# Semaphore accounting in the expert loop (credited waits, a renamed gather semaphore) and per-buffer store semaphores in the combine stage

A Trainium2 kernel in raw Bass, reviewed for correctness before it was run.

## The reference

~~~python
import jax
import jax.numpy as jnp
from jax import lax
import numpy as np
D_MODEL = 1024
BATCH = 1
SEQ = 1024
DEPTH = 1
N_META = 16
CHUNK = 64
N_PAD = CHUNK - N_META
EPS = 1e-6
HG_HEADS = 4
HG_EXPAND = 128
HG_VDIM = 128
HG_FDIM = HG_HEADS * HG_EXPAND
HG_WIDTH = HG_HEADS * HG_VDIM
ML_HEADS = 4
ML_QKDIM = 64
ML_VDIM = 128
ML_WIDTH = ML_HEADS * ML_VDIM
ML_CONV = 4
N_BRANCH = 2
IN_SPLITS = (
    HG_FDIM,
    2 * HG_FDIM,
    2 * HG_FDIM + HG_WIDTH,
    2 * HG_FDIM + 2 * HG_WIDTH,
    2 * HG_FDIM + 2 * HG_WIDTH + ML_WIDTH,
    2 * HG_FDIM + 2 * HG_WIDTH + 2 * ML_WIDTH,
    2 * HG_FDIM + 2 * HG_WIDTH + 2 * ML_WIDTH + 2 * ML_HEADS,
)
IN_TOTAL = IN_SPLITS[-1] + N_BRANCH * D_MODEL
N_EXPERTS = 32
TOP_K = 4
D_FF = 1024
SWIGLU_LIMIT = 7.0
SWIGLU_ALPHA = 1.702
MOE_BLOCK = 128
kernel_name = 'hybrid_hgrn2_mlstm_moe'
def _rms(x):
    xf = x.astype(jnp.float32)
    y = xf * lax.rsqrt(jnp.mean(xf * xf, axis=-1, keepdims=True) + EPS)
    return y.astype(x.dtype)
def rmsnorm(x, w):
    return _rms(x) * w
def head_rmsnorm(o, w):
    b, t, h, d = o.shape
    return _rms(o).reshape(b, t, h * d) * w
def to_chunks(a):
    b, t = a.shape[:2]
    a = a.reshape((b, t // CHUNK, CHUNK) + a.shape[2:])
    perm = (1, 0, 3, 2) + tuple(range(4, a.ndim))
    return a.transpose(perm)
def from_chunks(o):
    nc, b, h, l, d = o.shape
    return o.transpose(1, 0, 3, 2, 4).reshape(b, nc * l, h, d)
def causal_depthwise_conv(u, w, bias):
    c = u.shape[-1]
    y = lax.conv_general_dilated(
        u, w[:, None, :].astype(u.dtype), window_strides=(1,),
        padding=[(ML_CONV - 1, 0)], dimension_numbers=('NWC', 'WIO', 'NWC'),
        feature_group_count=c)
    return y + bias
def hgrn2_chunkwise(q, k, v, log_f):
    f32 = jnp.float32
    qc, kc, vc, gc = (to_chunks(a.astype(f32)) for a in (q, k, v, log_f))
    cum = jnp.cumsum(gc, axis=-2)
    causal = jnp.tril(jnp.ones((CHUNK, CHUNK), bool))[:, :, None]
    def step(state, inp):
        q_, k_, v_, b_ = inp
        diff = b_[..., :, None, :] - b_[..., None, :, :]
        decay = jnp.exp(jnp.where(causal, diff, -jnp.inf))
        scores = jnp.einsum('bhtd,bhsd,bhtsd->bhts', q_, k_, decay)
        o = (jnp.einsum('bhts,bhsv->bhtv', scores, v_)
             + jnp.einsum('bhtd,bhdv->bhtv', q_ * jnp.exp(b_), state))
        b_last = b_[..., -1:, :]
        new_state = (jnp.exp(b_last[..., 0, :])[..., None] * state
                     + jnp.einsum('bhsd,bhsv->bhdv', k_ * jnp.exp(b_last - b_), v_))
        return new_state, o
    bsz, _, heads, dk = q.shape
    state0 = jnp.zeros((bsz, heads, dk, v.shape[-1]), f32)
    _, o = lax.scan(step, state0, (qc, kc, vc, cum))
    return from_chunks(o)
def mlstm_chunkwise(q, k, v, log_i, log_f):
    f32 = jnp.float32
    dk = q.shape[-1]
    qc, kc, vc = (to_chunks(a.astype(f32)) for a in (q * (dk ** -0.5), k, v))
    ic, fc = (to_chunks(a.astype(f32)) for a in (log_i, log_f))
    cum = jnp.cumsum(fc, axis=-1)
    causal = jnp.tril(jnp.ones((CHUNK, CHUNK), bool))
    def step(carry, inp):
        s, n, m = carry
        q_, k_, v_, li, b_ = inp
        d = jnp.where(causal, b_[..., :, None] - b_[..., None, :] + li[..., None, :], -jnp.inf)
        a = b_ + m[..., None]
        m_t = jnp.maximum(a, jnp.max(d, axis=-1))
        w_intra = jnp.exp(d - m_t[..., None])
        w_inter = jnp.exp(a - m_t)
        qk = jnp.einsum('bhtd,bhsd->bhts', q_, k_) * w_intra
        num = (jnp.einsum('bhts,bhsv->bhtv', qk, v_)
               + w_inter[..., None] * jnp.einsum('bhtd,bhdv->bhtv', q_, s))
        den = jnp.sum(qk, axis=-1) + w_inter * jnp.einsum('bhtd,bhd->bht', q_, n)
        h = num / jnp.maximum(jnp.abs(den), jnp.exp(-m_t))[..., None]
        g_last = b_[..., -1]
        e = g_last[..., None] - b_ + li
        m_new = jnp.maximum(g_last + m, jnp.max(e, axis=-1))
        w_s = jnp.exp(e - m_new[..., None])
        w_p = jnp.exp(g_last + m - m_new)
        s_new = w_p[..., None, None] * s + jnp.einsum('bhs,bhsd,bhsv->bhdv', w_s, k_, v_)
        n_new = w_p[..., None] * n + jnp.einsum('bhs,bhsd->bhd', w_s, k_)
        return (s_new, n_new, m_new), h
    bsz, _, heads, _ = q.shape
    carry0 = (jnp.zeros((bsz, heads, dk, v.shape[-1]), f32),
              jnp.zeros((bsz, heads, dk), f32),
              jnp.zeros((bsz, heads), f32))
    _, h = lax.scan(step, carry0, (qc, kc, vc, ic, cum))
    return from_chunks(h)
def moe_ffn(xn, router_w, router_b, w_gu, b_gu, w_dn, b_dn):
    bsz, t, d = xn.shape
    n_tok = bsz * t
    xt = xn.reshape(n_tok, d)
    logits = (xt @ router_w + router_b).astype(jnp.float32)
    top_v, top_e = lax.top_k(logits, TOP_K)
    gate_w = jax.nn.softmax(top_v, axis=-1)
    n_assign = n_tok * TOP_K
    e_flat = top_e.reshape(n_assign).astype(jnp.int32)
    tok_flat = jnp.arange(n_assign, dtype=jnp.int32) // TOP_K
    w_flat = gate_w.reshape(n_assign)
    order = jnp.argsort(e_flat)
    e_sorted = e_flat[order]
    tok_sorted = tok_flat[order]
    w_sorted = w_flat[order]
    counts = jnp.bincount(e_flat, length=N_EXPERTS).astype(jnp.int32)
    starts = jnp.cumsum(counts) - counts
    padded = ((counts + MOE_BLOCK - 1) // MOE_BLOCK) * MOE_BLOCK
    pend = jnp.cumsum(padded)
    pstart = pend - padded
    dest = pstart[e_sorted] + (jnp.arange(n_assign, dtype=jnp.int32) - starts[e_sorted])
    n_blocks = -(-n_assign // MOE_BLOCK) + N_EXPERTS
    n_rows = n_blocks * MOE_BLOCK
    row_tok = jnp.full((n_rows,), n_tok, jnp.int32).at[dest].set(tok_sorted)
    row_w = jnp.zeros((n_rows,), jnp.float32).at[dest].set(w_sorted)
    block_e = jnp.minimum(
        jnp.searchsorted(pend, jnp.arange(n_blocks, dtype=jnp.int32) * MOE_BLOCK, side='right'),
        N_EXPERTS - 1)
    x_pad = jnp.concatenate([xt, jnp.zeros((1, d), xt.dtype)], axis=0)
    xb = x_pad[row_tok].reshape(n_blocks, MOE_BLOCK, d)
    def expert_block(args):
        xblk, e = args
        gu = xblk @ w_gu[e] + b_gu[e]
        gate = jnp.minimum(gu[:, 0::2], SWIGLU_LIMIT)
        up = jnp.clip(gu[:, 1::2], -SWIGLU_LIMIT, SWIGLU_LIMIT)
        act = (up + 1.0) * gate * jax.nn.sigmoid(SWIGLU_ALPHA * gate)
        return act @ w_dn[e] + b_dn[e]
    yb = lax.map(expert_block, (xb, block_e)).reshape(n_rows, d)
    y = jnp.zeros((n_tok + 1, d), jnp.float32).at[row_tok].add(
        yb.astype(jnp.float32) * row_w[:, None])
    return y[:n_tok].reshape(bsz, t, d).astype(xn.dtype)
def setup_inputs(seed: int = 0) -> dict:
    key = jax.random.key(seed)
    ks = jax.random.split(key, 32)
    f32 = jnp.float32
    def nrm(k, shape, scale):
        return jax.random.normal(k, shape, f32) * scale
    def gain(k, shape):
        return 1.0 + 0.02 * jax.random.normal(k, shape, f32)
    ml_gate_b = jnp.concatenate([
        nrm(ks[10], (DEPTH, ML_HEADS), 0.1),
        jnp.linspace(3.0, 6.0, ML_HEADS, dtype=f32)[None, :] + nrm(ks[11], (DEPTH, ML_HEADS), 0.1),
    ], axis=-1)
    return {
        'x': nrm(ks[0], (BATCH, SEQ, D_MODEL), 1.0),
        'meta_tokens': nrm(ks[1], (N_META, D_MODEL), 1.0),
        'hg_lb_logits': nrm(ks[2], (DEPTH + 1, HG_FDIM), 0.5),
        'norm_mix': gain(ks[3], (DEPTH, D_MODEL)),
        'w_in': nrm(ks[4], (DEPTH, D_MODEL, IN_TOTAL), D_MODEL ** -0.5),
        'hg_norm': gain(ks[5], (DEPTH, HG_WIDTH)),
        'ml_conv_w': nrm(ks[6], (DEPTH, ML_CONV, ML_WIDTH), ML_CONV ** -0.5),
        'ml_conv_b': nrm(ks[7], (DEPTH, ML_WIDTH), 0.01),
        'ml_wq': nrm(ks[8], (DEPTH, ML_HEADS, ML_VDIM, ML_QKDIM), ML_VDIM ** -0.5),
        'ml_wk': nrm(ks[9], (DEPTH, ML_HEADS, ML_VDIM, ML_QKDIM), ML_VDIM ** -0.5),
        'ml_wv': nrm(ks[12], (DEPTH, ML_HEADS, ML_VDIM, ML_VDIM), ML_VDIM ** -0.5),
        'ml_gate_b': ml_gate_b,
        'ml_norm': gain(ks[13], (DEPTH, ML_WIDTH)),
        'ml_skip': gain(ks[14], (DEPTH, ML_WIDTH)),
        'w_branch_hg': nrm(ks[15], (DEPTH, HG_WIDTH, D_MODEL), HG_WIDTH ** -0.5),
        'w_branch_ml': nrm(ks[16], (DEPTH, ML_WIDTH, D_MODEL), ML_WIDTH ** -0.5),
        'w_out': nrm(ks[17], (DEPTH, D_MODEL, D_MODEL), D_MODEL ** -0.5),
        'norm_ffn': gain(ks[18], (DEPTH, D_MODEL)),
        'router_w': nrm(ks[19], (DEPTH, D_MODEL, N_EXPERTS), D_MODEL ** -0.5),
        'router_b': nrm(ks[20], (DEPTH, N_EXPERTS), 0.01),
        'exp_w_gu': nrm(ks[21], (DEPTH, N_EXPERTS, D_MODEL, 2 * D_FF), D_MODEL ** -0.5),
        'exp_b_gu': nrm(ks[22], (DEPTH, N_EXPERTS, 2 * D_FF), 0.01),
        'exp_w_down': nrm(ks[23], (DEPTH, N_EXPERTS, D_FF, D_MODEL), D_FF ** -0.5),
        'exp_b_down': nrm(ks[24], (DEPTH, N_EXPERTS, D_MODEL), 0.01),
        'norm_final': gain(ks[25], (D_MODEL,)),
    }
def reference(x, meta_tokens, hg_lb_logits, norm_mix, w_in, hg_norm, ml_conv_w, ml_conv_b,
              ml_wq, ml_wk, ml_wv, ml_gate_b, ml_norm, ml_skip, w_branch_hg, w_branch_ml,
              w_out, norm_ffn, router_w, router_b, exp_w_gu, exp_b_gu, exp_w_down,
              exp_b_down, norm_final):
    f32 = jnp.float32
    bsz = x.shape[0]
    dt = x.dtype
    h = jnp.concatenate([
        jnp.zeros((bsz, N_PAD, D_MODEL), dt),
        jnp.broadcast_to(meta_tokens.astype(dt)[None], (bsz, N_META, D_MODEL)),
        x,
    ], axis=1)
    t = h.shape[1]
    valid = (jnp.arange(t) >= N_PAD)[None, :, None]
    lower_bounds = jnp.cumsum(jax.nn.softmax(hg_lb_logits.astype(f32), axis=0), axis=0)
    for l in range(DEPTH):
        xn = rmsnorm(h, norm_mix[l])
        proj = xn @ w_in[l]
        hq, hf, hi, hg, mm, mo, mif, gates = jnp.split(proj, IN_SPLITS, axis=-1)
        lb = lower_bounds[l]
        f = lb + (1.0 - lb) * jax.nn.sigmoid(hf.astype(f32))
        f = jnp.where(valid, f, 1.0)
        q_h = jax.nn.silu(hq).reshape(bsz, t, HG_HEADS, HG_EXPAND)
        k_h = (1.0 - f).reshape(bsz, t, HG_HEADS, HG_EXPAND)
        logf_h = jnp.log(f).reshape(bsz, t, HG_HEADS, HG_EXPAND)
        v_h = hi.reshape(bsz, t, HG_HEADS, HG_VDIM)
        o_h = hgrn2_chunkwise(q_h, k_h, v_h, logf_h).astype(dt)
        y_hg = head_rmsnorm(o_h, hg_norm[l]) * jax.nn.silu(hg)
        mm = jnp.where(valid, mm, 0.0)
        c = jax.nn.silu(causal_depthwise_conv(mm, ml_conv_w[l], ml_conv_b[l]))
        ch = c.reshape(bsz, t, ML_HEADS, ML_VDIM)
        mh = mm.reshape(bsz, t, ML_HEADS, ML_VDIM)
        q_m = jnp.einsum('bthc,hcd->bthd', ch, ml_wq[l])
        k_m = jnp.einsum('bthc,hcd->bthd', ch, ml_wk[l])
        v_m = jnp.einsum('bthc,hcd->bthd', mh, ml_wv[l])
        gi, gf = jnp.split(mif.astype(f32) + ml_gate_b[l].astype(f32), 2, axis=-1)
        log_i = jnp.where(valid, gi, -jnp.inf)
        log_fm = jnp.where(valid, jax.nn.log_sigmoid(gf), 0.0)
        o_m = mlstm_chunkwise(q_m, k_m, v_m, log_i, log_fm).astype(dt)
        y_ml = (head_rmsnorm(o_m, ml_norm[l]) + ml_skip[l] * c) * jax.nn.sigmoid(mo)
        g = jax.nn.sigmoid(gates).reshape(bsz, t, N_BRANCH, D_MODEL)
        merged = g[:, :, 0] * (y_hg @ w_branch_hg[l]) + g[:, :, 1] * (y_ml @ w_branch_ml[l])
        h = h + merged @ w_out[l]
        ffn_out = moe_ffn(rmsnorm(h[:, N_PAD:], norm_ffn[l]), router_w[l], router_b[l],
                          exp_w_gu[l], exp_b_gu[l], exp_w_down[l], exp_b_down[l])
        h = h.at[:, N_PAD:].add(ffn_out)
    return rmsnorm(h[:, N_PAD + N_META:], norm_final)
_drawn_inputs = setup_inputs
def setup_inputs(seed=0):
    import zlib
    import numpy as np
    out = dict(_drawn_inputs(seed))
    spreads = {}
    factors = {'ml_conv_b': 3.103,
     'ml_skip': 3.923,
     'exp_b_gu': 8.0,
     'exp_b_down': 8.0,
     'norm_final': 2.801}
    for name, (base, spread) in spreads.items():
        noise = np.random.default_rng([zlib.crc32(name.encode()), seed]).standard_normal(out[name].shape)
        drawn = base * np.exp(spread * noise) if base else spread * noise
        out[name] = jnp.asarray(drawn.astype(out[name].dtype))
    for name, factor in factors.items():
        out[name] = (out[name] * factor).astype(out[name].dtype)
    return out
~~~

## The kernel before

This version passed the check below.

Parts that the change does not touch are left out, as marked.

~~~python
import numpy as np
import concourse.bass as bass
from concourse import mybir
from contextlib import ExitStack
F32 = mybir.dt.float32
I32 = mybir.dt.int32
U32 = mybir.dt.uint32
ALU = mybir.AluOpType
ACT = mybir.ActivationFunctionType
AX = mybir.AxisListType
P = 128
D = 1024
KD = D // P
META, SEQ = 16, 1024
CH = 128
NCH = 3
SPAN = NCH * CH
NSPAN = 3
ROWS = NSPAN * SPAN
LEAD = ROWS - SEQ
PAD = LEAD - META
H = 4
W = 512
QK = 64
SUB = 16
NSUB = CH // SUB
EPS = 1e-6
NEG = -1e30
BIG = 1e34
E = 32
TOPK = 4
FF = 1024
CAP = 1024
NT = SEQ // P
MAIN, TAIL = 160, 64
TAB = E * CAP + 256
LIMIT, ALPHA = 7.0, 1.702
NOROW = 1 << 20
WC = 256
NRING = 4
C_HQ, C_HF, C_HI, C_HG, C_MM, C_MO, C_IF, C_G0 = 0, 512, 1024, 1536, 2048, 2560, 3072, 3080
C_G1 = C_G0 + D
class Events:
    def __init__(self, nc, ctx):
        self.nc, self.ctx, self.made = nc, ctx, {}
    def __call__(self, name):
        if name not in self.made:
            self.made[name] = self.ctx.enter_context(self.nc.semaphore(name))
        return self.made[name]
class Banks:
    def __init__(self, nbanks):
        self.n, self.at, self.jobs, self.count, self.owner = nbanks, 0, {}, {"A": 0, "D": 0}, {}
        self.total = 0
    def add(self, name, engine, width=1):
        at = self.at if self.at + width <= self.n else 0
        before = [self.owner[b] for b in range(at, at + width) if b in self.owner]
        waits = {}
        for e, c in before:
            waits[e] = max(waits.get(e, 0), c)
        self.count[engine] += 1
        self.total += 1
        for b in range(at, at + width):
            self.owner[b] = (engine, self.count[engine])
        self.at = at + width
        self.jobs[name] = (at, self.total, waits, engine)
    def bank(self, name):
        return self.jobs[name][0]
# ... lines 68 to 135 left out
def build(nc, ins, out, dbg=None):
    with ExitStack() as top:
        ev = Events(nc, top)
        def dram(name, shape, dt=F32):
            return nc.dram_tensor(name, shape, dt, kind="ExternalOutput" if dbg else "Internal").ap()
        d = {
            "h": dram("h_rows", [ROWS, D]),
            "xn": dram("xn_rows", [ROWS, D]),
            "table": dram("row_table", [TAB, 2], I32),
            "y": dram("y_rows", [TOPK * SEQ, D]),
        }
        lg = top.enter_context(nc.sbuf_tensor("lg", [P, NSPAN * NCH, E], F32))
        ident = top.enter_context(nc.sbuf_tensor("ident", [P, P], F32))
# ... lines 149 to 151 left out
def mixer(nc, ins, d, lg, ident, ev):
    with ExitStack() as ctx:
        def sb(name, shape, dt=F32):
            return ctx.enter_context(nc.sbuf_tensor(name, shape, dt))
# ... lines 156 to 168 left out
        VA = P + 2
# ... lines 170 to 199 left out
        ps = ctx.enter_context(nc.psum_tensor("ps", [P, 8, 512], F32))
# ... lines 201 to 203 left out
        J = span_jobs()
        L = weight_chunks()
# ... lines 206 to 217 left out
        SETUP = ("const", "smallw", "lbs")
# ... lines 219 to 235 left out
        ENGINES = 5
        def span_end(eng, s):
            eng.nop().then_inc(ev("span_ended"), 1)
            eng.wait_ge(ev("span_cleared"), s + 1)
            eng.nop()
        w_in = ins["w_in"].rearrange("l (k p) n -> p (l k) n", p=P)
        wbh = ins["w_branch_hg"].rearrange("l (k p) n -> p (l k) n", p=P)
        wbm = ins["w_branch_ml"].rearrange("l (k p) n -> p (l k) n", p=P)
        w_out = ins["w_out"].rearrange("l (k p) n -> p (l k) n", p=P)
        xin = ins["rows"].rearrange("(i p) n -> p i n", p=P)
        hrows = d["h"].rearrange("(i p) n -> p i n", p=P)
        nrows = d["xn"].rearrange("(i p) n -> p i n", p=P)
# ... lines 248 to 301 left out
        def _(dve):
            v = nc.vector
            seq = [0]
            def link(ins_, *also):
# ... lines 306 to 308 left out
                for name in also:
                    dve.sem_inc(ev(name), 1)
            def freed(name):
                assert J.jobs[name][3] == "D"
                dve.sem_inc(ev("D_freed"), 1)
            def ready(name):
                dve.wait_ge(ev("ps_ready"), J.ready(name))
# ... lines 316 to 321 left out
            with dve.Fori(0, NSPAN) as s:
# ... lines 323 to 337 left out
                for j in range(H):
                    link(v.tensor_scalar(conv[:, j], mmT[:, j, 0:SPAN], cw[:, 0, j:j + 1], cb[:, j:j + 1],
                                         ALU.mult, ALU.add))
                    for w in range(1, 4):
                        link(v.scalar_tensor_tensor(conv[:, j], mmT[:, j, w:w + SPAN], cw[:, w, j:j + 1],
                                                    conv[:, j], ALU.mult, ALU.add))
                    dve.sem_inc(ev("conv_lin"), 1)
                for j in range(H):
                    dve.wait_ge(ev("hf_sig"), j + 1)
                    link(v.tensor_scalar(tmp1[:, j], tmp1[:, j], oml[:, j:j + 1], lb[:, j:j + 1], ALU.mult, ALU.add))
                dve.sem_inc(ev("f_ready"), 1)
                link(v.tensor_scalar(kh[:], tmp1, -1.0, 1.0, ALU.mult, ALU.add))
                for j in range(H):
# ... lines 351 to 385 left out
                for c in range(NCH):
                    cs = slice(c * CH, (c + 1) * CH)
                    end = slice((c + 1) * CH - 1, (c + 1) * CH)
                    link(v.tensor_tensor_scan(rm[:, cs], rc[:, cs], rc[:, cs], mst[:, c:c + 1], ALU.max, ALU.max))
                    link(v.tensor_tensor(mst[:, c + 1:c + 2], rb[:, end], rm[:, end], ALU.add))
                    link(v.tensor_scalar(mneg[:, c:c + 1], rm[:, end], -1.0, None, ALU.mult))
                link(v.tensor_tensor(rb[:], rb[:], rm[:], ALU.add), "rows")
                link(v.memset(padneg[:], 0.0))
                dve.wait_ge(ev("row_exps"), 1)
                for c in range(NCH):
                    end = slice((c + 1) * CH - 1, (c + 1) * CH)
                    link(v.tensor_scalar(dwp[:, c], ident[0:H, 0:H], ra[:, end], None, ALU.mult))
                dve.sem_inc(ev("dwp"), 1)
                for i in range(NCH):
                    ready(("vm", i))
# ... lines 401 to 410 left out
                for c in range(NCH):
                    cs = slice(c * CH, (c + 1) * CH)
                    for i in range(NSUB):
                        n_s = (i + 1) * SUB
                        dve.wait_ge(ev("kexp"), c * NSUB + i + 1)
                        link(v.scalar_tensor_tensor(kdec[:, :, i, 0:n_s], kdec[:, :, i, 0:n_s], BIG,
                                                    kh[:, :, c * CH:c * CH + n_s], ALU.min, ALU.mult))
                    dve.sem_inc(ev("kdec"), 1)
                    ready(("mb", c))
                    if c:
                        dve.wait_ge(ev("ps_ready"), J.ready(("intra", c - 1)))
                    for h in range(H):
                        link(v.scalar_tensor_tensor(wgt[:, h], bank(("mb", c)).rearrange("p (h t) -> p h t", h=H)[:, h],
                                                    cols[:, c, 0, h:h + 1], mge[:], ALU.add, ALU.min))
                    dve.sem_inc(ev("wexp_arg"), 1)
                    freed(("mb", c))
                    link(v.tensor_tensor(kw[:], kt[:, c], cols[:, c, 3].rearrange("p (h o) -> p h o", o=1)
# ... lines 428 to 438 left out
                    for h in range(H):
                        link(v.scalar_tensor_tensor(sh[:, h], sh[:, h], ebl[:, h, c:c + 1],
                                                    bank(("ds", c)).rearrange("p (h t) -> p h t", h=H)[:, h],
                                                    ALU.mult, ALU.add))
                    dve.sem_inc(ev("sh_new"), 1)
                    freed(("ds", c))
                    dve.wait_ge(ev("inter_sc"), c + 1)
# ... lines 446 to 451 left out
                    for h in range(H):
                        link(v.scalar_tensor_tensor(sm[:, h, 0:P + 1], sm[:, h, 0:P + 1], wpb[:, c, h:h + 1],
                                                    two(("dm", c), QK)[:, h // 2, h % 2], ALU.mult, ALU.add))
                    dve.sem_inc(ev("sm_new"), 1)
                    freed(("dm", c))
                    den = nd[:, :, P:P + 1].rearrange("p h o -> p (h o)")
                    link(v.scalar_tensor_tensor(hs[:, 0], den, -1.0, den, ALU.mult, ALU.max))
                    link(v.tensor_tensor(hs[:, 0], hs[:, 0], cols[:, c, 2], ALU.max))
                    link(v.reciprocal(hs[:, 0], hs[:, 0]))
                    if c:
# ... lines 462 to 495 left out
                for u in range(4):
                    for i in range(NCH):
# ... lines 498 to 500 left out
                        freed(("wo", u, i))
                dve.sem_inc(ev("h_ready"), 1)
                for i in range(NCH):
                    dve.wait_ge(ev("ss2"), i + 1)
# ... lines 505 to 514 left out
        def _(act):
            a = nc.scalar
            seq = [0]
            def link(ins_, *also):
# ... lines 519 to 521 left out
                for name in also:
                    act.sem_inc(ev(name), 1)
            def freed(name):
                assert J.jobs[name][3] == "A"
                act.sem_inc(ev("A_freed"), 1)
            def ready(name):
                act.wait_ge(ev("ps_ready"), J.ready(name))
            act.wait_ge(ev("lbd"), 1)
            a.activation(lb[:], lb[:], ACT.Sigmoid, scale=-1.0).then_inc(ev("lbs"), 1)
            with act.Fori(0, NSPAN) as s:
# ... lines 532 to 585 left out
                for i in range(NCH):
                    ready(("kt", i))
                    link(a.copy(kt[:, i].rearrange("p h d -> p (h d)"), bank(("kt", i), P, H * QK)), "kt")
                    freed(("kt", i))
                act.wait_ge(ev("rows"), 1)
                for c in range(NCH):
                    cs = slice(c * CH, (c + 1) * CH)
# ... lines 593 to 649 left out
        def _(pe):
# ... lines 651 to 661 left out
            with pe.Fori(0, NSPAN) as s:
# ... lines 663 to 674 left out
                def project(name, u, jobs, kt_, rhs):
                    weights(name, u)
                    for j in range(2):
# ... lines 678 to 681 left out
                        done(last)
                def rows(name, u, jobs, lhs):
                    weights(name, u)
                    for i in range(NCH):
# ... lines 686 to 690 left out
                for name in ("mm", "hf", "hi", "hq", "hg", "mo"):
                    for u in range(2):
                        if name == "hi":
                            rows(name, u, [("hi", u, i) for i in range(NCH)], xT)
                        else:
                            project(name, u, [(name, 2 * u + j) for j in range(2)], KD, xT)
# ... lines 697 to 801 left out
                for u in range(4):
                    rows("wo", u, [("wo", u, i) for i in range(NCH)], merged)
                pe.wait_ge(ev("xn_ready"), NCH)
                for k in range(KD):
# ... lines 806 to 818 left out
        def _(sp):
# ... lines 820 to 822 left out
            with sp.Fori(0, NSPAN) as s:
# ... lines 824 to 834 left out
                sp.wait_ge(ev("rows_stored"), 32)
                sp.nop().then_inc(ev("span_ended"), 1)
                sp.wait_ge(ev("span_ended"), ENGINES * (s + 1))
                sp.nop().then_inc(ev("span_clearing"), 1)
                for name in [m for m in ev.made if m not in setup]:
                    sp.sem_clear(ev(name))
                sp.nop().then_inc(ev("span_cleared"), 1)
def from_routing(nc, ins, d, lg, ident, ev, out):
    with ExitStack() as ctx:
        def sb(name, shape, dt=F32):
            return ctx.enter_context(nc.sbuf_tensor(name, shape, dt))
# ... lines 846 to 853 left out
def routing(nc, ins, d, lg, ident, ev, dest, gw, ntail, biasT, eps2):
    with ExitStack() as ctx:
        def sb(name, shape, dt=F32):
            return ctx.enter_context(nc.sbuf_tensor(name, shape, dt))
# ... lines 858 to 871 left out
        ps = ctx.enter_context(nc.psum_tensor("rps", [P, 4, 512], F32))
# ... lines 873 to 906 left out
        def _(dve):
# ... lines 908 to 913 left out
            for i in range(NT):
                link(v.max(top[:, i], lg[:, NSPAN * NCH - NT + i]))
                link(v.max_index(topi[:, i], top[:, i], lg[:, NSPAN * NCH - NT + i]))
            link(v.tensor_copy(topf[:], topi[:]))
# ... lines 918 to 927 left out
            for i in range(NT):
                link(v.tensor_tensor(before[:, i + 1], before[:, i], chosen[:, i], ALU.add))
            dve.sem_inc(ev("chosen"), 1)
            link(v.tensor_tensor(gw[:], top[:, :, 0:TOPK], top[:, :, 0:1].broadcast_to([P, NT, TOPK]), ALU.subtract))
            dve.sem_inc(ev("gw_arg"), 1)
            dve.wait_ge(ev("gw_exp"), 1)
            link(v.tensor_reduce(wsum[:].rearrange("p t o -> p (t o)"), gw[:], AX.X, ALU.add))
            link(v.reciprocal(wsum[:], wsum[:]))
            link(v.tensor_tensor(gw[:], gw[:], wsum[:].broadcast_to([P, NT, TOPK]), ALU.mult))
            dve.wait_ge(ev("ranks"), 1)
            rank = ps[:, 0, 0:NT * E].rearrange("p (t e) -> p t e", e=E)
            link(v.tensor_tensor(before[:, 0:NT], rank, ebase[:].rearrange("p (o e) -> p o e", o=1)
                                 .broadcast_to([P, NT, E]), ALU.add))
            for k in range(TOPK):
                link(v.tensor_tensor(prod[:], hot[:, k], before[:, 0:NT], ALU.mult))
                link(v.tensor_reduce(destf[:, k], prod[:], AX.X, ALU.add))
            link(v.tensor_copy(dest[:], destf[:]))
            dve.sem_inc(ev("dest"), 1)
            link(v.tensor_copy(cntf[:, 0], ps[0:1, 1, 0:E]))
            link(v.memset(cntf[:, 1], 0.0))
            for m in range(-(-(CAP - MAIN) // TAIL)):
                link(v.scalar_tensor_tensor(cntf[:, 1], cntf[:, 0], float(MAIN + m * TAIL), cntf[:, 1],
                                            ALU.is_gt, ALU.add))
            link(v.tensor_copy(ntail[:], cntf[:, 1]))
            dve.wait_ge(ev("bias_cols"), 1)
            link(v.tensor_copy(biasT[:, 0:12].rearrange("p a e -> p (a e)"), ps[:, 2, 0:12 * E]))
            link(v.tensor_copy(biasT[:, 12:24].rearrange("p a e -> p (a e)"), ps[:, 3, 0:12 * E]))
        @block.scalar
        def _(act):
            act.wait_ge(ev("gw_arg"), 1)
            nc.scalar.activation(gw[:], gw[:], ACT.Exp).then_inc(ev("gw_exp"), 1)
        @block.tensor
        def _(pe):
            t = nc.tensor
            pe.wait_ge(ev("biases"), 32)
            gu = bgu[:].rearrange("e (j p two) -> e two j p", two=2, p=P)
            for n in range(24):
                src = gu[:, n // 8, n % 8] if n < 16 else bdn[:, (n - 16) * P:(n - 15) * P]
                last = t.transpose(ps[:, 2 + n // 12, (n % 12) * E:(n % 12 + 1) * E], src, ident[0:E, 0:E])
            last.then_inc(ev("bias_cols"), 1)
            pe.wait_ge(ev("chosen"), 1)
            pe.wait_ge(ev("r_const"), 3)
            for i in range(NT):
                o = ps[:, 0, i * E:(i + 1) * E]
                t.matmul(o, tri[:], chosen[:, i], start=True, stop=False)
                t.matmul(o, ones[:], before[:, i], start=False, stop=True)
            t.matmul(ps[:, 1, 0:E], ones[:], before[:, NT], start=True, stop=True).then_inc(ev("ranks"), 1)
def experts(nc, ins, d, ident, ev, ntail, biasT):
    with ExitStack() as ctx:
        def sb(name, shape, dt=F32):
            return ctx.enter_context(nc.sbuf_tensor(name, shape, dt))
        NGP, NDP, PC = 4, 2, 512
        wgu = sb("wgu", [P, NGP, KD, PC])
        wdn = sb("wdn", [P, NDP, KD, PC])
        REST = MAIN - P
        ids1, ids2 = sb("ids1", [P, 2], I32), sb("ids2", [REST, 2], I32)
        to1, to2 = sb("to1", [P, 1], I32), sb("to2", [REST, 1], I32)
        xg1, xg2 = sb("xg1", [P, D]), sb("xg2", [REST, D])
        xT = sb("exT", [P, KD, MAIN])
        gt, ut = sb("gt", [P, 2, MAIN]), sb("ut", [P, 2, MAIN])
        sg = sb("sg", [P, 2, MAIN])
        actT = sb("actT", [P, KD, MAIN])
        yT = sb("yT", [P, KD, MAIN])
        yr1, yr2 = sb("yr1", [P, D]), sb("yr2", [REST, D])
        bcol = sb("bcol", [P, 24])
        ps = ctx.enter_context(nc.psum_tensor("eps", [P, 8, 512], F32))
        BANKS = {"x": (0, 1), "gu": (2, 3, 4, 5), "dn": (6, 7), "yr": (1, 0)}
        PIECES = NGP + NDP
        def parts(n):
            return (P, n - P) if n > P else (n // 2, n // 2)
        def bank(kind, k):
            b = BANKS[kind]
            return b[k % len(b)]
        wgu_v = ins["exp_w_gu"].rearrange("l e (k p) n -> p (l e) k n", p=P)
        wdn_v = ins["exp_w_down"].rearrange("l e (k p) n -> p (l e) k n", p=P)
        def over_blocks(eng, name, body, each=None):
            reg = eng.alloc_register(name)
            eng.reg_mov(reg, 0)
            with eng.Fori(0, E) as e:
                if each:
                    each(e)
                more = eng.value_load(ntail[0:1, bass.ds(e, 1)], min_val=0, max_val=-(-(CAP - MAIN) // TAIL))
                with eng.If(more > 0):
                    with eng.Fori(0, more) as i:
                        body(e, TAIL, eng.snap(reg, min_val=0, max_val=512), e * CAP + MAIN + i * TAIL)
                        eng.reg_add(reg, reg, 1)
                with eng.Else():
                    eng.nop()
                body(e, MAIN, eng.snap(reg, min_val=0, max_val=512), e * CAP)
                eng.reg_add(reg, reg, 1)
            return eng.snap(reg, min_val=0, max_val=512)
        block = ctx.enter_context(nc.Block())
        @block.sync
        def _(sp):
            sp.nop().then_inc(ev("pieces_free"), PIECES)
            with sp.Fori(0, E) as e:
                for p in range(PIECES):
                    sp.wait_ge(ev("pieces_free"), e * PIECES + p + 1)
                    if p < NGP:
                        dst, src = wgu[:, p], wgu_v[:, bass.ds(e, 1), :, p * PC:(p + 1) * PC]
                    else:
                        q = p - NGP
                        dst, src = wdn[:, q], wdn_v[:, bass.ds(e, 1), :, q * PC:(q + 1) * PC]
                    sp.nop()
                    sp.dma_start(dst, src.rearrange("p o k n -> p (o k) n")).then_inc(ev(f"piece{p}"), 16)
        @block.gpsimd
        def _(pool):
            g = nc.gpsimd
            def store_rows():
                for src, to in ((yr1, to1), (yr2, to2)):
                    g.indirect_dma_start(out=d["y"], out_offset=bass.IndirectOffsetOnAxis(ap=to[:], axis=0),
                                         in_=src[:], in_offset=None, bounds_check=TOPK * SEQ - 1,
                                         oob_is_err=False).then_inc(ev("y_stored"), 16)
            def body(e, n, blk, row0):
                n1, n2 = parts(n)
                pool.wait_ge(ev("rows"), blk * 32)
                pool.nop().then_inc(ev("pool_turn"), 1)
                g.dma_start(ids1[0:n1], d["table"][bass.ds(row0, n1), :]).then_inc(ev("ids"), 16)
                g.dma_start(ids2[0:n2], d["table"][bass.ds(row0 + n1, n2), :]).then_inc(ev("ids"), 16)
                pool.wait_ge(ev("ids"), blk * 32 + 32)
                pool.wait_ge(ev("x_banks"), blk * 3)
                pool.nop().then_inc(ev("pool_turn"), 1)
                for xg, ids, m in ((xg1, ids1, n1), (xg2, ids2, n2)):
                    g.indirect_dma_start(out=xg[0:m], out_offset=None, in_=d["xn"],
                                         in_offset=bass.IndirectOffsetOnAxis(ap=ids[0:m, 0:1], axis=0))\
                        .then_inc(ev("rows"), 16)
                pool.wait_ge(ev("y_rows"), blk * 4)
                pool.nop().then_inc(ev("pool_turn"), 1)
                store_rows()
                pool.wait_ge(ev("y_stored"), blk * 32 + 32)
                pool.nop().then_inc(ev("pool_turn"), 1)
                for to, ids, m, whole in ((to1, ids1, n1, P), (to2, ids2, n2, REST)):
                    if m < whole:
                        g.memset(to[:], NOROW).then_inc(ev("to_cleared"), 1)
                        g.drain()
                    g.tensor_copy(to[0:m], ids[0:m, 1:2]).then_inc(ev("to_set"), 1)
                pool.wait_ge(ev("to_set"), blk * 2 + 4)
                pool.nop().then_inc(ev("pool_turn"), 1)
            for buf, value in ((to1, NOROW), (to2, NOROW)):
                g.memset(buf[:], value).then_inc(ev("to_set"), 1)
            for buf in (yr1, yr2):
                g.memset(buf[:], 0.0).then_inc(ev("yr_blank"), 1)
            pool.wait_ge(ev("to_set"), 2)
            pool.wait_ge(ev("yr_blank"), 2)
            total = over_blocks(pool, "pool_blk", body)
            pool.wait_ge(ev("y_rows"), total * 4)
            pool.nop().then_inc(ev("pool_turn"), 1)
            store_rows()
            pool.wait_ge(ev("y_stored"), total * 32 + 32)
            pool.nop().then_inc(ev("pool_turn"), 1)
        @block.tensor
        def _(pe):
            t = nc.tensor
            def body(e, n, blk, row0):
                n1, n2 = parts(n)
                def piece_done(name, value):
                    if n == MAIN:
                        pe.wait_ge(ev(name), value)
                        pe.sem_inc(ev("pieces_free"), 1)
                pe.wait_ge(ev("rows"), blk * 32 + 32)
                for m in range(3):
                    if m == 0:
                        pe.wait_ge(ev("y_rows"), blk * 4)
                        pe.nop().then_inc(ev("pe_turn"), 1)
                    if m == 2:
                        pe.wait_ge(ev("xT_made"), blk * 3 + 1)
                        pe.nop().then_inc(ev("pe_turn"), 1)
                    for k in range(3 * m, min(3 * m + 3, KD)):
                        o = ps[:, bank("x", m), (k % 3) * MAIN:(k % 3) * MAIN + n]
                        t.transpose(o[:, 0:n1], xg1[0:n1, k * P:(k + 1) * P], ident[0:n1, 0:n1])
                        last = t.transpose(o[:, n1:n], xg2[0:n2, k * P:(k + 1) * P], ident[0:n2, 0:n2])
                    last.then_inc(ev("x_banks"), 1)
                for jj in range(8):
                    if jj == 0:
                        pe.wait_ge(ev("xT_made"), blk * 3 + 3)
                    pe.wait_ge(ev("gu_read"), blk * 8 + jj + 1)
                    if jj % 2 == 0:
                        pe.wait_ge(ev(f"piece{jj // 2}"), e * 16 + 16)
                    for two in range(2):
                        o = ps[:, bank("gu", jj), two * 256:two * 256 + n]
                        for k in range(KD):
                            c = (jj % 2) * 256 + two
                            last = t.matmul(o, wgu[:, jj // 2, k, c:c + 255:2], xT[:, k, 0:n],
                                            start=k == 0, stop=k == KD - 1)
                    last.then_inc(ev("gu_banks"), 1)
                    if jj and jj % 2 == 0:
                        piece_done("gu_banks", blk * 8 + jj)
                for m in range(3):
                    if m == 0:
                        pe.wait_ge(ev("act_made"), blk * 8 + 8)
                    if m == 2:
                        pe.wait_ge(ev("yT_made"), blk * 3 + 1)
                    for j in range(3 * m, min(3 * m + 3, KD)):
                        if j % 4 == 0:
                            pe.wait_ge(ev(f"piece{NGP + j // 4}"), e * 16 + 16)
                        o = ps[:, bank("dn", m), (j % 3) * MAIN:(j % 3) * MAIN + n]
                        for k in range(KD):
                            last = t.matmul(o, wdn[:, j // 4, k, (j % 4) * P:(j % 4 + 1) * P], actT[:, k, 0:n],
                                            start=k == 0, stop=k == KD - 1)
                    last.then_inc(ev("dn_banks"), 1)
                    if m == 0:
                        piece_done("gu_banks", blk * 8 + 8)
                for q in range(4):
                    half, rest = q % 2, q // 2
                    if q == 0:
                        pe.wait_ge(ev("yT_made"), blk * 3 + 2)
                    if q == 1:
                        pe.wait_ge(ev("yT_made"), blk * 3 + 3)
                    if q >= 2:
                        pe.wait_ge(ev("y_rows"), blk * 4 + q - 1)
                    pe.nop().then_inc(ev("pe_turn"), 1)
                    a, z = (0, n1) if rest == 0 else (n1, n)
                    for j in range(4):
                        last = t.transpose(ps[0:z - a, bank("yr", q), j * P:(j + 1) * P],
                                           yT[:, half * 4 + j, a:z], ident[:])
                    last.then_inc(ev("yr_banks"), 1)
                    if q == 0:
                        piece_done("dn_banks", blk * 3 + 2)
                        piece_done("dn_banks", blk * 3 + 3)
            over_blocks(pe, "pe_blk", body)
        @block.vector
        def _(dve):
            v = nc.vector
            def each(e):
                v.tensor_copy(bcol[:], biasT[:, :, bass.ds(e, 1)].rearrange("p a o -> p (a o)")).then_inc(ev("bcol"), 1)
                dve.wait_ge(ev("bcol"), e + 1)
                dve.nop()
            def body(e, n, blk, row0):
                n1, n2 = parts(n)
                def finish(jj):
                    s = jj % 2
                    dve.wait_ge(ev("sg_made"), blk * 8 + jj + 1)
                    v.tensor_tensor(actT[:, jj, 0:n], ut[:, s, 0:n], sg[:, s, 0:n], ALU.mult).then_inc(ev("act_made"), 1)
                for jj in range(8):
                    s = jj % 2
                    dve.wait_ge(ev("gu_banks"), blk * 8 + jj + 1)
                    if jj != 1:
                        dve.wait_ge(ev("act_made"), blk * 8 + max(jj - 1, 0))
                    b = ps[:, bank("gu", jj)]
                    v.tensor_scalar(gt[:, s, 0:n], b[:, 0:n], bcol[:, jj:jj + 1], LIMIT, ALU.add, ALU.min)\
                        .then_inc(ev("g_made"), 1)
                    v.tensor_scalar(ut[:, s, 0:n], b[:, 256:256 + n], bcol[:, 8 + jj:9 + jj], LIMIT, ALU.add, ALU.min)\
                        .then_inc(ev("gu_read"), 1)
                    dve.wait_ge(ev("gu_read"), blk * 8 + jj + 1 + 4)
                    v.tensor_scalar(ut[:, s, 0:n], ut[:, s, 0:n], -LIMIT, 1.0, ALU.max, ALU.add)\
                        .then_inc(ev("u_made"), 1)
                    dve.wait_ge(ev("u_made"), blk * 8 + jj + 1)
                    v.tensor_tensor(ut[:, s, 0:n], ut[:, s, 0:n], gt[:, s, 0:n], ALU.mult).then_inc(ev("ug_made"), 1)
                    dve.wait_ge(ev("ug_made"), blk * 8 + jj + 1)
                    if jj:
                        finish(jj - 1)
                finish(7)
                for q in range(4):
                    half, rest = q % 2, q // 2
                    dve.wait_ge(ev("yr_banks"), blk * 4 + q + 1)
                    if q == 0:
                        dve.wait_ge(ev("y_stored"), blk * 32 + 32)
                    dst = (yr1, yr2)[rest]
                    m = (n1, n2)[rest]
                    v.tensor_copy(dst[0:m, half * 512:(half + 1) * 512], ps[0:m, bank("yr", q)]).then_inc(ev("y_rows"), 1)
            dve.nop().then_inc(ev("gu_read"), 4)
            over_blocks(dve, "dve_blk", body, each)
        @block.scalar
        def _(act):
            a = nc.scalar
            def body(e, n, blk, row0):
                n1, n2 = parts(n)
                for m in range(3):
                    act.wait_ge(ev("x_banks"), blk * 3 + m + 1)
                    w = min(3, KD - 3 * m)
                    src = ps[:, bank("x", m), 0:w * MAIN].rearrange("p (k n) -> p k n", k=w)[:, :, 0:n]
                    a.copy(xT[:, 3 * m:3 * m + w, 0:n], src).then_inc(ev("xT_made"), 1)
                for jj in range(8):
                    s = jj % 2
                    act.wait_ge(ev("g_made"), blk * 8 + jj + 1)
                    if jj >= 2:
                        act.wait_ge(ev("act_made"), blk * 8 + jj - 1)
                    a.activation(sg[:, s, 0:n], gt[:, s, 0:n], ACT.Sigmoid, scale=ALPHA).then_inc(ev("sg_made"), 1)
                for m in range(3):
                    act.wait_ge(ev("dn_banks"), blk * 3 + m + 1)
                    for j in range(3 * m, min(3 * m + 3, KD)):
                        last = a.activation(yT[:, j, 0:n], ps[:, bank("dn", m), (j % 3) * MAIN:(j % 3) * MAIN + n],
                                            ACT.Identity, bias=bcol[:, 16 + j:17 + j])
                    last.then_inc(ev("yT_made"), 1)
            over_blocks(act, "act_blk", body)
def combine(nc, ins, d, ev, dest, gw, eps2, out):
    with ExitStack() as ctx:
        def sb(name, shape, dt=F32):
            return ctx.enter_context(nc.sbuf_tensor(name, shape, dt))
        NBUF = 4
        yg = sb("yg", [P, NBUF, TOPK, D])
        acc = sb("acc", [P, NBUF, D])
        sq = sb("sq", [P, D])
        nfin = sb("nfin", [P, D])
        s2 = sb("s2", [P, NT, 2])
        block = ctx.enter_context(nc.Block())
        hrows = d["h"][LEAD:ROWS].rearrange("(i p) n -> i p n", p=P)
        yrows = d["y"].rearrange("(k i p) n -> i p k n", k=TOPK, p=P)
        orows = out.rearrange("(i p) n -> i p n", p=P)
        @block.sync
        def _(sp):
            sp.dma_start(nfin[:], ins["norm_final"].rearrange("(o n) -> o n", o=1).broadcast_to([P, D])).then_inc(ev("nfin"), 16)
            for i in range(NT):
                if i >= NBUF:
                    sp.wait_ge(ev("out_stored"), 16 * (i - NBUF + 1))
                sp.dma_start(acc[:, i % NBUF], hrows[i]).then_inc(ev(f"hl{i % NBUF}"), 16)
                sp.dma_start(yg[:, i % NBUF], yrows[i]).then_inc(ev(f"yg{i % NBUF}"), 16)
                if i >= 1:
                    sp.wait_ge(ev("final"), i)
                    sp.dma_start(orows[i - 1], acc[:, (i - 1) % NBUF]).then_inc(ev("out_stored"), 16)
            sp.wait_ge(ev("final"), NT)
            sp.dma_start(orows[NT - 1], acc[:, (NT - 1) % NBUF]).then_inc(ev("out_stored"), 16)
            sp.wait_ge(ev("out_stored"), 16 * NT)
        @block.vector
        def _(dve):
            v = nc.vector
            n = [0]
            def link(ins_):
                n[0] += 1
                ins_.then_inc(ev("c_step"), 1)
                dve.wait_ge(ev("c_step"), n[0])
            dve.wait_ge(ev("nfin"), 16)
            for i in range(NT):
                b = i % NBUF
                dve.wait_ge(ev(f"hl{b}"), 16 * (i // NBUF + 1))
                dve.wait_ge(ev(f"yg{b}"), 16 * (i // NBUF + 1))
                for k in range(TOPK):
                    link(v.scalar_tensor_tensor(acc[:, b], yg[:, b, k], gw[:, i, k:k + 1], acc[:, b], ALU.mult, ALU.add))
                dve.sem_inc(ev("summed"), 1)
                dve.wait_ge(ev("c_rms"), i + 1)
                link(v.reciprocal(s2[:, i, 1:2], s2[:, i, 0:1]))
                link(v.scalar_tensor_tensor(acc[:, b], acc[:, b], s2[:, i, 1:2], nfin[:], ALU.mult, ALU.mult))
                dve.sem_inc(ev("final"), 1)
        @block.scalar
        def _(act):
            a = nc.scalar
            for i in range(NT):
                act.wait_ge(ev("summed"), i + 1)
                a.activation(sq[:], acc[:, i % NBUF], ACT.Square, accum_out=s2[:, i, 0:1]).then_inc(ev("c_sq"), 1)
                act.wait_ge(ev("c_sq"), i + 1)
                a.activation(s2[:, i, 0:1], s2[:, i, 0:1], ACT.Sqrt, scale=1.0 / D, bias=eps2[:, 0:1]).then_inc(ev("c_rms"), 1)
_SMALL = ["hg_lb_logits", "norm_mix", "w_in", "hg_norm", "ml_conv_w", "ml_conv_b", "ml_wq", "ml_wk", "ml_wv",
          "ml_gate_b", "ml_norm", "ml_skip", "w_branch_hg", "w_branch_ml", "w_out", "norm_ffn", "router_w",
          "router_b", "exp_w_gu", "exp_b_gu", "exp_w_down", "exp_b_down", "norm_final"]
def kernel(**inputs):
    import concourse.bacc as bacc
    from concourse.bass_utils import run_bass_kernel_spmd
    nc = bacc.Bacc("TRN2", target_bir_lowering=False, num_devices=1)
    arrays = {n: np.ascontiguousarray(inputs[n]) for n in _SMALL}
    x, meta = np.asarray(inputs["x"]), np.asarray(inputs["meta_tokens"])
    arrays["rows"] = np.concatenate([np.zeros((PAD, D), x.dtype), meta, x[0]], axis=0)
    ins = {n: nc.dram_tensor(n, a.shape, mybir.dt.from_np(a.dtype), kind="ExternalInput").ap() for n, a in arrays.items()}
    out = nc.dram_tensor("out", [SEQ, D], F32, kind="ExternalOutput").ap()
    build(nc, ins, out)
    r = run_bass_kernel_spmd(nc, [arrays], core_ids=[0])
    return r.results[0]["out"].reshape(1, SEQ, D)
~~~

## The change

The expert stage starts `x_banks`, `y_rows` and `act_made` with one block's worth of credit, so every wait on them asks for a positive count and the first block needs no special meaning. The row gathers get a semaphore of their own, `gathered`. Pool waits for it at the end of a block instead of at the start of the next one. The combine stage gives each of its four output buffers its own store semaphore, so a wait names exactly the store that must have landed.

~~~diff
--- before.py
+++ after.py
@@ -1039,20 +1039,18 @@
                                          in_=src[:], in_offset=None, bounds_check=TOPK * SEQ - 1,
                                          oob_is_err=False).then_inc(ev("y_stored"), 16)
             def body(e, n, blk, row0):
                 n1, n2 = parts(n)
-                pool.wait_ge(ev("rows"), blk * 32)
-                pool.nop().then_inc(ev("pool_turn"), 1)
                 g.dma_start(ids1[0:n1], d["table"][bass.ds(row0, n1), :]).then_inc(ev("ids"), 16)
                 g.dma_start(ids2[0:n2], d["table"][bass.ds(row0 + n1, n2), :]).then_inc(ev("ids"), 16)
                 pool.wait_ge(ev("ids"), blk * 32 + 32)
-                pool.wait_ge(ev("x_banks"), blk * 3)
+                pool.wait_ge(ev("x_banks"), blk * 3 + 3)
                 pool.nop().then_inc(ev("pool_turn"), 1)
                 for xg, ids, m in ((xg1, ids1, n1), (xg2, ids2, n2)):
                     g.indirect_dma_start(out=xg[0:m], out_offset=None, in_=d["xn"],
                                          in_offset=bass.IndirectOffsetOnAxis(ap=ids[0:m, 0:1], axis=0))\
-                        .then_inc(ev("rows"), 16)
-                pool.wait_ge(ev("y_rows"), blk * 4)
+                        .then_inc(ev("gathered"), 16)
+                pool.wait_ge(ev("y_rows"), blk * 4 + 4)
                 pool.nop().then_inc(ev("pool_turn"), 1)
                 store_rows()
                 pool.wait_ge(ev("y_stored"), blk * 32 + 32)
                 pool.nop().then_inc(ev("pool_turn"), 1)
@@ -1061,17 +1059,18 @@
                         g.memset(to[:], NOROW).then_inc(ev("to_cleared"), 1)
                         g.drain()
                     g.tensor_copy(to[0:m], ids[0:m, 1:2]).then_inc(ev("to_set"), 1)
                 pool.wait_ge(ev("to_set"), blk * 2 + 4)
+                pool.wait_ge(ev("gathered"), blk * 32 + 32)
                 pool.nop().then_inc(ev("pool_turn"), 1)
             for buf, value in ((to1, NOROW), (to2, NOROW)):
                 g.memset(buf[:], value).then_inc(ev("to_set"), 1)
             for buf in (yr1, yr2):
                 g.memset(buf[:], 0.0).then_inc(ev("yr_blank"), 1)
             pool.wait_ge(ev("to_set"), 2)
             pool.wait_ge(ev("yr_blank"), 2)
             total = over_blocks(pool, "pool_blk", body)
-            pool.wait_ge(ev("y_rows"), total * 4)
+            pool.wait_ge(ev("y_rows"), total * 4 + 4)
             pool.nop().then_inc(ev("pool_turn"), 1)
             store_rows()
             pool.wait_ge(ev("y_stored"), total * 32 + 32)
             pool.nop().then_inc(ev("pool_turn"), 1)
@@ -1083,12 +1082,12 @@
                 def piece_done(name, value):
                     if n == MAIN:
                         pe.wait_ge(ev(name), value)
                         pe.sem_inc(ev("pieces_free"), 1)
-                pe.wait_ge(ev("rows"), blk * 32 + 32)
+                pe.wait_ge(ev("gathered"), blk * 32 + 32)
                 for m in range(3):
                     if m == 0:
-                        pe.wait_ge(ev("y_rows"), blk * 4)
+                        pe.wait_ge(ev("y_rows"), blk * 4 + 4)
                         pe.nop().then_inc(ev("pe_turn"), 1)
                     if m == 2:
                         pe.wait_ge(ev("xT_made"), blk * 3 + 1)
                         pe.nop().then_inc(ev("pe_turn"), 1)
@@ -1113,9 +1112,9 @@
                     if jj and jj % 2 == 0:
                         piece_done("gu_banks", blk * 8 + jj)
                 for m in range(3):
                     if m == 0:
-                        pe.wait_ge(ev("act_made"), blk * 8 + 8)
+                        pe.wait_ge(ev("act_made"), blk * 8 + 16)
                     if m == 2:
                         pe.wait_ge(ev("yT_made"), blk * 3 + 1)
                     for j in range(3 * m, min(3 * m + 3, KD)):
                         if j % 4 == 0:
@@ -1133,9 +1132,9 @@
                         pe.wait_ge(ev("yT_made"), blk * 3 + 2)
                     if q == 1:
                         pe.wait_ge(ev("yT_made"), blk * 3 + 3)
                     if q >= 2:
-                        pe.wait_ge(ev("y_rows"), blk * 4 + q - 1)
+                        pe.wait_ge(ev("y_rows"), blk * 4 + q - 1 + 4)
                     pe.nop().then_inc(ev("pe_turn"), 1)
                     a, z = (0, n1) if rest == 0 else (n1, n)
                     for j in range(4):
                         last = t.transpose(ps[0:z - a, bank("yr", q), j * P:(j + 1) * P],
@@ -1143,8 +1142,9 @@
                     last.then_inc(ev("yr_banks"), 1)
                     if q == 0:
                         piece_done("dn_banks", blk * 3 + 2)
                         piece_done("dn_banks", blk * 3 + 3)
+            pe.sem_inc(ev("x_banks"), 3)
             over_blocks(pe, "pe_blk", body)
         @block.vector
         def _(dve):
             v = nc.vector
@@ -1161,9 +1161,9 @@
                 for jj in range(8):
                     s = jj % 2
                     dve.wait_ge(ev("gu_banks"), blk * 8 + jj + 1)
                     if jj != 1:
-                        dve.wait_ge(ev("act_made"), blk * 8 + max(jj - 1, 0))
+                        dve.wait_ge(ev("act_made"), blk * 8 + max(jj - 1, 0) + 8)
                     b = ps[:, bank("gu", jj)]
                     v.tensor_scalar(gt[:, s, 0:n], b[:, 0:n], bcol[:, jj:jj + 1], LIMIT, ALU.add, ALU.min)\
                         .then_inc(ev("g_made"), 1)
                     v.tensor_scalar(ut[:, s, 0:n], b[:, 256:256 + n], bcol[:, 8 + jj:9 + jj], LIMIT, ALU.add, ALU.min)\
@@ -1184,25 +1184,27 @@
                         dve.wait_ge(ev("y_stored"), blk * 32 + 32)
                     dst = (yr1, yr2)[rest]
                     m = (n1, n2)[rest]
                     v.tensor_copy(dst[0:m, half * 512:(half + 1) * 512], ps[0:m, bank("yr", q)]).then_inc(ev("y_rows"), 1)
+            dve.sem_inc(ev("y_rows"), 4)
+            dve.sem_inc(ev("act_made"), 8)
             dve.nop().then_inc(ev("gu_read"), 4)
             over_blocks(dve, "dve_blk", body, each)
         @block.scalar
         def _(act):
             a = nc.scalar
             def body(e, n, blk, row0):
                 n1, n2 = parts(n)
                 for m in range(3):
-                    act.wait_ge(ev("x_banks"), blk * 3 + m + 1)
+                    act.wait_ge(ev("x_banks"), blk * 3 + m + 1 + 3)
                     w = min(3, KD - 3 * m)
                     src = ps[:, bank("x", m), 0:w * MAIN].rearrange("p (k n) -> p k n", k=w)[:, :, 0:n]
                     a.copy(xT[:, 3 * m:3 * m + w, 0:n], src).then_inc(ev("xT_made"), 1)
                 for jj in range(8):
                     s = jj % 2
                     act.wait_ge(ev("g_made"), blk * 8 + jj + 1)
                     if jj >= 2:
-                        act.wait_ge(ev("act_made"), blk * 8 + jj - 1)
+                        act.wait_ge(ev("act_made"), blk * 8 + jj - 1 + 8)
                     a.activation(sg[:, s, 0:n], gt[:, s, 0:n], ACT.Sigmoid, scale=ALPHA).then_inc(ev("sg_made"), 1)
                 for m in range(3):
                     act.wait_ge(ev("dn_banks"), blk * 3 + m + 1)
                     for j in range(3 * m, min(3 * m + 3, KD)):
@@ -1228,17 +1230,18 @@
         def _(sp):
             sp.dma_start(nfin[:], ins["norm_final"].rearrange("(o n) -> o n", o=1).broadcast_to([P, D])).then_inc(ev("nfin"), 16)
             for i in range(NT):
                 if i >= NBUF:
-                    sp.wait_ge(ev("out_stored"), 16 * (i - NBUF + 1))
+                    sp.wait_ge(ev(f"out_stored{i % NBUF}"), 16 * (i // NBUF))
                 sp.dma_start(acc[:, i % NBUF], hrows[i]).then_inc(ev(f"hl{i % NBUF}"), 16)
                 sp.dma_start(yg[:, i % NBUF], yrows[i]).then_inc(ev(f"yg{i % NBUF}"), 16)
                 if i >= 1:
                     sp.wait_ge(ev("final"), i)
-                    sp.dma_start(orows[i - 1], acc[:, (i - 1) % NBUF]).then_inc(ev("out_stored"), 16)
+                    sp.dma_start(orows[i - 1], acc[:, (i - 1) % NBUF]).then_inc(ev(f"out_stored{(i - 1) % NBUF}"), 16)
             sp.wait_ge(ev("final"), NT)
-            sp.dma_start(orows[NT - 1], acc[:, (NT - 1) % NBUF]).then_inc(ev("out_stored"), 16)
-            sp.wait_ge(ev("out_stored"), 16 * NT)
+            sp.dma_start(orows[NT - 1], acc[:, (NT - 1) % NBUF]).then_inc(ev(f"out_stored{(NT - 1) % NBUF}"), 16)
+            for b in range(NBUF):
+                sp.wait_ge(ev(f"out_stored{b}"), 16 * (NT // NBUF))
         @block.vector
         def _(dve):
             v = nc.vector
             n = [0]
~~~

## The check

The check is the build for the chip, then a run in the instruction-level simulator with its race detector on. The run must end, and the outputs must be finite and agree with the reference within bounds. The ways it can end:

A. it passes
B. a data race: two accesses to the same memory (SBUF, PSUM or DRAM) that nothing orders, a PSUM bank conflict among them
C. a semaphore race: a wait that different increments can meet, or an increment or clear that is not ordered with a wait and can change what the wait sees
D. deadlock or hang: instructions wait on each other for ever, whether the build finds the cycle, the simulator stops, or the run times out
E. NaN or inf turns up in an output or on the way
F. wrong values: finite, but they differ from the reference by more than the check allows
G. a read of memory that was never written or still holds another tile's data, or an access out of bounds
H. the build refuses the kernel: no space, an operand or instruction that the hardware rules do not allow, or a check of the builder such as low-precision accumulation
I. the chip stops the program with an error

## The review, before the run

**`x_banks` (PE increments; Pool and ACT wait).** The credit is `pe.sem_inc(ev("x_banks"), 3)`, and each block then adds 3. Before block b's transposes the value is 3 + 3b. Pool's `blk * 3 + 3` therefore means that all earlier transposes have finished reading `xg1`/`xg2`. ACT's `blk * 3 + m + 1 + 3` means group m of this block. PE cannot pass block b's count until `gathered` reaches 32b + 32, which needs Pool past its wait. All increments come from PE, and the credit precedes any transpose.

**`y_rows` (DVE increments; Pool and PE wait).** The credit is 4, with 4 per block. There are four waits: Pool's body `blk * 4 + 4`, Pool's tail `total * 4 + 4`, PE's m == 0 `blk * 4 + 4`, and PE's `blk * 4 + q - 1 + 4`. All four are shifted. At q = 2 in block 0, PE needs 5, the copy of q = 0 out of bank 1, which q = 2 rewrites. At q = 3 it needs 6, the copy out of bank 0. DVE's first copy of block b waits for `y_stored >= blk * 32 + 32`, so Pool has already passed its own `y_rows` wait.

**`act_made` (DVE increments; DVE, ACT and PE wait).** The credit is 8, with 8 per block.
- PE needs `blk * 8 + 16`, which is the whole current block.
- DVE at jj = 0 needs 8b + 8, the previous block. At jj = 2 it needs 8b + 9, which `finish(0)` gave during jj = 1.
- ACT at jj = 2 needs 8b + 9, the release of `sg` slot 0. At jj = 7 it needs 8b + 14.
- No unshifted wait on this name remains in the stage.

`gu_read` keeps its existing credit of 4 and its waits are unchanged.

**`gathered` and the ids buffers.** Two gathers add 16 each, and both waits ask for the full 32b + 32. The wait removed from the head of the body reappears at its tail as `pool.wait_ge(ev("gathered"), blk * 32 + 32)`. The next `ids1`/`ids2` load thus still follows the gathers that read them as offsets. The `to_set` wait of 2b + 4 covers the `tensor_copy` reads, since two memsets and two copies per block give that count. The next gathers also need PE's `x_banks`, so they cannot top up PE's earlier wait.

**Deadlock.** In block 0, Pool needs `x_banks` 3 and `y_rows` 4, both given before the loops on PE and DVE. It stores the blank rows to out-of-bounds targets, which brings `y_stored` to 32. DVE needs that at q = 0. In block b, Pool needs only PE's and DVE's block b − 1. The tail wait on `gathered` depends on DMAs already issued. After the loop, `total * 4 + 4` is exactly DVE's final count.

**Credits as completion signals.** The Trainium skill page on PSUM says a sequencer instruction's increment does not prove that engine work has finished. Here the credits stand for no work, so nothing is claimed early. Real counts still sit on the transposes, copies and multiplies.

**`out_stored{b}` in combine.** NT = 8 and NBUF = 4. At i = 4 the wait is `out_stored0 >= 16`, for store 0 issued at i = 1. At i = 7 it is `out_stored3 >= 16`, for store 3 issued at i = 4. Store 4 uses semaphore 0 only after that first wait. Every semaphore ends at 32 = 16 · (8 // 4), the closing waits' value. This follows the skill's DMA page, which wants one semaphore per in-flight slot. Reloads of `acc` and `yg` still follow `final` through the store.

**Other checks.** Shapes, dtypes, PSUM banks, arithmetic and SBUF sizes are untouched. The removed `pool_turn` nop has no waiter in the code shown. The mixer's span clear lists only names made by then and runs before the expert stage.

**Least trust.** Four more semaphores are held to the end of the build, and the full list of names is partly hidden. The visible stages suggest fewer than the 256 on the core, of which some are reserved. The other doubt is whether the hidden lines already use `gathered`; a leftover count there would let PE through early.

A 88%, B 2%, C 4%, D 2%, E 0.5%, F 0.5%, G 0.5%, H 2%, I 0.5%.

Forecast: A.

## The result

The version passed the check.

## Which parts matter

Each of these was run through the same check:

- the change without its part at lines 1053 to 1073 (from `.then_inc(ev("rows"), 16)`) of the kernel before: deadlocked ("DeadlockException: Deadlock detected! / simulate(): machine quiescent with 6 timeline(s) still parked — deadlock: /   core 0 I-3372: parked on SemWait { wait: SyncWait { sync_type: semaphore, id: 200, ant_name: Some("x_banks"), wait_mode: sem_ge_reg, wait_value: None, wait_reg: Some("Pool_tmp_3369") }, receive_overhead_ns: 8 }")
- the change without its part at lines 1087 to 1117 (from `pe.wait_ge(ev("rows"), blk * 32 + 32)`) of the kernel before: deadlocked ("DeadlockException: Deadlock detected! / simulate(): machine quiescent with 6 timeline(s) still parked — deadlock: /   core 0 I-3372: parked on SemWait { wait: SyncWait { sync_type: semaphore, id: 200, ant_name: Some("x_banks"), wait_mode: sem_ge_reg, wait_value: None, wait_reg: Some("Pool_tmp_3369") }, receive_overhead_ns: 8 }")
- the change without its part at lines 1204 to 1240 (from `act.wait_ge(ev("act_made"), blk * 8 + jj - 1)`) of the kernel before: passed the check

## Why

**The rename holds because both sides moved together.** Pool's gathers now end in `.then_inc(ev("gathered"), 16)`, and PE waits with `pe.wait_ge(ev("gathered"), blk * 32 + 32)`. Two gathers per block make the full 32.

Two runs with a part left out decide this place. In the first, the gathers still raised `rows` while PE waited on `gathered`. In the second, PE waited on `rows` while the gathers raised `gathered`. Both deadlocked, with Pool "parked on SemWait" for `x_banks`.

The order of events follows from the code. In block 0 Pool asks `x_banks` for 3, and `pe.sem_inc(ev("x_banks"), 3)` supplies that before PE's loop. Pool finishes block 0, loads the next ids and asks for 6. The missing 3 come from PE's transposes, which stand after PE's gather wait. No one raises the name PE waits on; the mixer also uses `rows`, but its span end clears it. So Pool waits for PE, and PE waits for an increment that never comes. The printed line names only Pool's wait, so PE's place is counted from the code. Both runs also left some `y_rows` or `act_made` waits unraised, but a lower threshold cannot park an engine.

**The ids buffers.** The wait at the head of Pool's body became `pool.wait_ge(ev("gathered"), blk * 32 + 32)` at its end. The next load into `ids1`/`ids2` therefore follows the gathers that read them. The first run lacked this wait too, but it stopped on the deadlock.

**The credits.** A credit works only if every wait that needs it is raised by the same amount.
- `x_banks`: Pool asks `blk * 3 + 3` and ACT asks `blk * 3 + m + 1 + 3`. Had Pool's wait stayed at `blk * 3`, the credit alone would have let block 1's gathers overwrite `xg1` before block 0's transposes (not run).
- `y_rows`: Pool's two waits and PE's two are all raised by 4. An unraised Pool wait would let block 1 store rows before block 0's copies (not run alone).
- `act_made`: PE asks `blk * 8 + 16`, the whole current block. Left at `blk * 8 + 8`, block 0's credit would meet it while `actT` was still being written (not run alone).

**One raised wait is not needed.** The third run left out ACT's shifted `act_made` wait and the split of `out_stored`, and it passed. For ACT the code explains it. From jj = 2 on, DVE itself waits for `blk * 8 + max(jj - 1, 0) + 8` before it issues the `tensor_scalar` that raises `g_made`. ACT waits for `g_made` first, so the multiply that read that `sg` slot has already finished. ACT's own `act_made` wait only repeats this.

**Combine.** Each `out_stored{b}` carries two stores and ends at 32, as the closing loop asks. A buffer is reloaded only after its own previous store. The shared counter passed as well, so the check does not tell the two forms apart.

**Not settled.** No run isolates the `x_banks`, `y_rows` or `act_made` thresholds on PE, DVE or Pool, nor the credits themselves. Their need is reasoned from the code.

## On a chip

The check passed with one `out_stored` for all stores and with one per buffer, so it does not show what the split is worth on a chip. The Trainium skill's DMA page reports, measured on trn2, that two DMAs in flight on one semaphore can meet a wait before the earlier one has fully landed. No run on a chip is shown.

## The review in hindsight

The forecast was right. The deciding step was the per-name count: each credit was set against every wait on `x_banks`, `y_rows` and `act_made`, with the conclusion for `act_made` "No unshifted wait on this name remains in the stage." The deadlock paragraph also saw that Pool's block 0 runs on the credits, which is how Pool got past its first `x_banks` wait in both deadlocked runs.

One omission did not affect the result. The review rightly reads ACT's `8b + 9` at jj = 2 as "the release of `sg` slot 0", but does not say that another chain already gives it. The third run passed with that wait unshifted. DVE's own `act_made` wait, followed by `g_made`, already orders the reuse, so the line is redundant.

A smaller omission: the review worried about a leftover count on `gathered`, but did not remark that the old name `rows` is visibly also used in the mixer. The rename ends that sharing.

## What to carry to other kernels

When a semaphore is renamed, check the increments and all waits as one set: either side left on the old name deadlocked here, and the printed line of the report, which shows one of six parked timelines, named an engine further down the chain, not the one whose wait could not be met. When a counter is given a starting credit, list every wait on it and settle for each whether it must be raised by the credit: the waits that count finished work here are, while PE's `gu_read` wait is not, because that credit of 4 stands for four free banks. Then ask of each wait whether another chain already implies it, because a part left out may pass for that reason alone. A passing run does not justify one semaphore for several DMAs in flight; the Trainium skill's DMA page asks for one per slot.
